# A change to a kernel

A Trainium2 kernel in raw Bass. Each change is traced through the code before it is run; then its result is given, and at the end why.

## The inputs

From the reference program:

~~~python
D_MODEL = 1024
BATCH = 1
SEQ = 512
DEPTH = 2
CTX_LEN = 256
GRID_W = 64
HEAD_DIM = 64
N_HEADS = D_MODEL // HEAD_DIM
CONV_CH = D_MODEL // 2
FOURIER_CH = D_MODEL // 2
FOURIER_GROUP = 64
CONV_WIDTH = 3
WIN_ROWS = 8
WIN_COLS = 16
D_FF = 4 * D_MODEL
N_MOD = 6
EPS = 1e-6
N_META = 16
BLOCK = 128
META_PAD = BLOCK - N_META
ROPE_THETA = 10000.0
NORM_EPS = 1e-6
NEG_INF = -1e30
SWA_HEADS = D_MODEL // (2 * HEAD_DIM)
SWA_KV_HEADS = SWA_HEADS // 4
SWA_GROUP = SWA_HEADS // SWA_KV_HEADS
SWA_WINDOW = 128
SWA_WIDTH = SWA_HEADS * HEAD_DIM
SWA_KV_WIDTH = SWA_KV_HEADS * HEAD_DIM
CONV_CHANNELS = D_MODEL // 2
CONV_WIDTH_2 = 31
CONV_LN_EPS = 1e-5
SB_HEADS = D_MODEL // HEAD_DIM
SB_WIDTH = SB_HEADS * HEAD_DIM
AB_SPLITS = (SWA_WIDTH, SWA_KV_WIDTH, SWA_KV_WIDTH, SWA_WIDTH, 2 * CONV_CHANNELS, CONV_CHANNELS)
AB_IN = sum(AB_SPLITS)
AB_MIX = SWA_WIDTH + CONV_CHANNELS
SB_SPLITS = (SB_WIDTH, SB_WIDTH, SB_WIDTH, SB_WIDTH)
SB_IN = sum(SB_SPLITS)
def setup_inputs(seed=0):
    out = dict(first_inputs(seed))
    for name, value in second_inputs(seed + 1).items():
        if name != "x":
            out[name + "_2"] = value
    return out
def setup_inputs(seed=0):
    import zlib
    import numpy as np
    out = dict(_drawn_inputs(seed))
    spreads = {}
    factors = {'norm_mix_g': 3.977,
     'norm_mlp_g': 17.908,
     'na_q_g': 200.0,
     'na_k_g': 200.0,
     'na_rpb': 200.0,
     'ab_sinks_2': 200.0,
     'ab_conv_ln_b_2': 200.0,
     'meta_tokens_2': 5.068,
     'ab_pre_norm_2': 40.083,
     'ab_conv_b_2': 64.0,
     'ab_conv_ln_g_2': 64.0,
     'ab_post_norm_2': 64.0,
     'sb_pre_norm_2': 56.862,
     'sb_post_norm_2': 64.0,
     'ctx': 6.788,
     'c_ctx': 6.223,
     'na_w_qkv': 5.338,
     'na_w_out': 5.375}
    for name, (base, spread) in spreads.items():
        noise = np.random.default_rng([zlib.crc32(name.encode()), seed]).standard_normal(out[name].shape)
        drawn = base * np.exp(spread * noise) if base else spread * noise
        out[name] = __import__('jax').numpy.asarray(drawn.astype(out[name].dtype))
    for name, factor in factors.items():
        out[name] = (out[name] * factor).astype(out[name].dtype)
    return out
~~~

## The kernel

This version passes the check below. Parts that the changes do not touch are left out, as marked.

~~~python
from contextlib import ExitStack
import numpy as np
import concourse.bass as bass
from concourse import mybir
F32 = mybir.dt.float32
F32R = mybir.dt.float32r
ALU = mybir.AluOpType
ACT = mybir.ActivationFunctionType
AX_X = mybir.AxisListType.X
P = 128
D = 1024
KT_D = D // P
NX = 512
NC = 256
NM = 16
N1 = NX + NC
N2 = NX + NM
HD = 64
# ... lines 19 to 21 left out
D_FF = 4 * D
CHUNKS = D_FF // 512
HALF = D // 2
TAPS = 31
# ... lines 26 to 30 left out
SW = 776
# ... lines 32 to 39 left out
def ada_tiles():
    first = [(("in1", i), 0) for i, n in IN1_ADA.items() for _ in range(n)] + [(("out1", m), 0) for m in range(4) for _ in range(2)]
# ... lines 42 to 54 left out
def _order():
# ... lines 56 to 59 left out
    for layer in range(2):
# ... lines 61 to 71 left out
    def down(layer, c):
        for i in range(4):
            t(("down", layer, c, i))
    for layer in range(2):
# ... lines 76 to 107 left out
TILE = {key: i for i, key in enumerate(TILES)}
# ... lines 109 to 115 left out
def _groups():
    g = GROUPS.append
    def norm(r):
# ... lines 119 to 152 left out
    def down(layer, c):
# ... lines 154 to 203 left out
GROUP = {key: i for i, key in enumerate(GROUPS)}
# ... lines 205 to 208 left out
NH = (NX + NM) // 2
# ... lines 210 to 217 left out
def conv_plan():
    plan, done, spare = [[] for _ in range(26)], [0] * 4, 0.0
    for i in range(26):
        ready = [j for j in range(4) if i >= 2 * j + 2 and done[j] < TAPS]
        spare += 5.83 - 1.2 - 0.75 * (i < 8 and i % 2 or 9 <= i < 14) - 0.9 * (9 <= i < 14) if 2 <= i < 22 else 0
        n = 10 ** 6 if i == 25 else 4 if i >= 22 else int(spare / 0.77)
        while n > 0 and ready:
# ... lines 225 to 230 left out
            ready = [j for j in ready if done[j] < TAPS]
    return plan
CONV_PLAN = conv_plan()
VEC = {}
def _vec():
    at = 0
# ... lines 237 to 243 left out
CON = {}
def _con():
    at = 0
# ... lines 247 to 257 left out
def build(nc, stream, xT, ctxT, metaT, vecs, consts, d64, ropes, rpb, out):
    with ExitStack() as ctx:
        def sb(name, shape, dt=F32, scope=ctx):
            return scope.enter_context(nc.sbuf_tensor(name, shape, dt))
        def sem(name):
            return ctx.enter_context(nc.semaphore(name))
        def sems(name, n):
            return [sem(f"{name}{i}") for i in range(n)]
        XT = sb("XT", [P, KT_D, N1])
# ... lines 267 to 269 left out
        S = sb("S", [P, 4 * SW])
# ... lines 271 to 278 left out
        S0, S1, S2, S3 = (S[:, i * SW:(i + 1) * SW] for i in range(4))
        def v(name, j=None, n=1):
            at, width = VEC[name]
            return vec[:, at:at + width] if j is None else vec[:, at + j:at + j + n]
        def c_(name):
            at, width = CON[name]
            return con[:, at:at + width]
        with ExitStack() as s:
# ... lines 287 to 296 left out
            GH1 = sb("GH1", [P, KT_D, N1], F32R, s)
# ... lines 298 to 300 left out
            GL1 = sb("GL1", [P, KT_D, N1], F32R, s)
# ... lines 302 to 342 left out
        with ExitStack() as s:
            HH4 = sb("HH4", [P, KT_D, N2], F32R, s)
            HL4 = sb("HL4", [P, KT_D, N2], F32R, s)
            QR = sb("QR", [P, 4, N2], F32, s)
            KR = sb("KR", [P, 2, N2], F32, s)
# ... lines 348 to 352 left out
            SGA = sb("SGA", [P, 4, N2], F32, s)
            SGB = sb("SGB", [P, 4, N2], F32, s)
# ... lines 355 to 380 left out
        ps = ctx.enter_context(nc.psum_tensor("ps", [P, 8, 512], F32))
        def pair(g):
            q, kind = g % 4, GROUPS[g][0]
            flat = ps[:, 2 * q:2 * q + 2, :].rearrange("p b n -> p (b n)")
            half2 = kind in ("in3", "rot", "out3", "k4")
            return flat[:, 512 - N2 // 2:512 + N2 // 2] if half2 else flat
# ... lines 387 to 425 left out
        def sem(name):
            return ctx.enter_context(nc.semaphore(name))
# ... lines 428 to 445 left out
        ps_free = sems("ps_free", 4)
# ... lines 447 to 454 left out
        cond_zero = sem("cond_zero")
        cond_mul = sem("cond_mul")
# ... lines 457 to 462 stand in the diff
        h_ready = sem("h_ready")
        zpad_set = sem("zpad_set")
# ... lines 465 to 529 left out
        y_sq = sem("y_sq")
        y_sq_used = sem("y_sq_used")
        post_rstd = sem("post_rstd")
# ... lines 533 to 539 left out
        def turn(index, q=None, step=0):
            return index // 4 if q is None else index // 4 + (step // 4) * q
        def tile_turn(n, q=None, step=0):
            return turn(n - ADA_ALL, q, step)
        NORM_N = [N1, N1, N1, NX, N2, N2]
        NORM_H = [(HH1, HL1), (HH1, HL1), (HH2, HL2), (HH3, HL3), (HH4, HL4), (HH5, HL5)]
        NORM_G = ["gmix0", "gmlp0", "gmix1", "gmlp1", "pre3", "pre4"]
# ... lines 547 to 552 stand in the diff
            return [(t, min(P, n - t * P)) for t in range((n + P - 1) // P)]
        ROOT, RSTD = small[:, 16:22], small[:, 24:30]
        def wait_x(eng, r, j):
            if r == 0:
                eng.wait_ge(x_in, 16)
                eng.wait_ge(ctx_in, 16)
            elif r == 5:
                eng.wait_ge(x_done, j + 1)
            else:
                eng.wait_ge(ps_free[X_GROUP[r](j) % 4], turn(X_GROUP[r](j)) + 1)
            if r == 4:
                eng.wait_ge(meta_in, 16)
        def mod_col(layer, sec, j, e):
            at = 2 * (KT_D * sec + j) + e
            return mod[layer][:, at:at + 1]
        MLP_N = [N1, NX]
        MLP_H = [(HH1, HL1), (HH3, HL3)]
        MLP_T = [2 * 8, 2 * 8]
        MLP_G = [2 * 14, 2 * 12]
# ... lines 572 to 679 left out
        def _(pool):
# ... lines 681 to 699 left out
            def rotate(i):
                g = GROUP["rot", i]
                pool.wait_ge(ps_full[g % 4], turn(g) + 1)
                t, dst = (S0, S1)[i % 2][:, 0:N2], KR[:, 0, :] if i == 0 else QR[:, i - 1, :]
# ... lines 704 to 717 left out
            for k in range(NS):
# ... lines 719 to 721 left out
                nc.gpsimd.tensor_tensor(p, p, r.broadcast_to([P, 2, 512]), ALU.mult).then_inc(p_norm, 1)
# ... lines 723 to 725 left out
            for i in range(5):
                first, n = n, min(TILE["in3", 12 + i], TILE["in3", 2]) + 1
                split_tiles(first, n)
                rotate(i)
            for k in range(NU):
# ... lines 731 to 739 left out
                nc.gpsimd.tensor_tensor(p, p, r, ALU.mult).then_inc(sw_norm, 1)
            between = (TILE["out3", KT_D - 1] + 4) // 4 * 4
            split_tiles(TILE["out3", 2], between)
# ... lines 743 to 747 left out
        def _(act):
            AHEAD = 3
            def upper(n, q=None, st=0, sg=0):
                slot = n % 4
                act.wait_ge(raw_loaded[slot], 16 * tile_turn(n, q, st) + 16)
                if n >= ADA_ALL + 4:
# ... lines 754 to 758 left out
                    elif kind == "g4" or kind in ("q4", "k4") and i:
                        last = ("g", i) if kind == "g4" else ("q" if kind == "q4" else "k1", i - 1)
                        act.wait_ge(side_full, SIDE_AT[last] + 1)
                    else:
                        g = last_group(n - 4)
                        act.wait_ge(ps_full[g % 4], turn(g, q, sg) + 1)
                nc.scalar.activation(WH[:, slot, :], raw[:, slot, :], ACT.Copy).then_inc(hi_done[slot], 1)
# ... lines 766 to 768 left out
            def full(g, q=None, sg=0):
                act.wait_ge(ps_full[g % 4], turn(g, q, sg) + 1)
            def free(g, q=None, sg=0):
                act.wait_ge(ps_free[g % 4], turn(g, q, sg) + 1)
# ... lines 773 to 776 left out
            def root(g, n):
                full(g)
                for rows, a, b in token_parts(n):
# ... lines 780 to 791 stand in the diff
                for j in range(squared, KT_D):
                    square(r, j)
                root(GROUP["normc", r], n)
                after_squares()
                for j in range(KT_D):
# ... lines 797 to 799 left out
                    t = (S0, S1)[j % 2]
                    if NORM_MOD[r] is None:
                        nc.scalar.activation(hh[:, j, 0:n], t[:, 0:n], ACT.Copy).then_inc(h_hi, 1)
                        continue
                    layer, sec = NORM_MOD[r]
# ... lines 805 to 809 left out
                    nc.scalar.activation(o, i, ACT.Identity, bias=mod_col(layer, sec, j, 0)).then_inc(h_hi, 1)
            for part, (cols, loaded) in enumerate(((slice(0, NX), x_in), (slice(NX, N1), ctx_in))):
                act.wait_ge(loaded, 16)
                for j in range(KT_D):
                    if j >= 3:
                        act.wait_ge(first_sum[part], j - 2)
                    dst = (S0, S1)[j % 2] if j else S2
                    nc.scalar.activation(dst[:, cols], XT[:, j, cols], ACT.Square).then_inc(first_sq[part], 1)
# ... lines 818 to 820 left out
            for i in range(16):
                ahead(TILE["in1", i])
                g = GROUP["in1", i]
                if i < 4:
                    full(g)
                    nc.scalar.activation(FT[:, i, :], pair(g)[:, 0:N1], ACT.Copy).then_inc(ps_free[g % 4], 1)
                elif i % 3 == 1:
# ... lines 828 to 833 left out
                    nc.scalar.activation(S0[:, 0:N1], pair(g)[:, 0:N1], ACT.Copy).then_inc(ps_free[g % 4], 1)
                if i >= 4 and i % 3 == 0:
                    j = (i - 4) // 3
                    act.wait_ge(ay_done, j + 1)
                    nc.scalar.activation(GH1[:, j, :], S3[:, 0:N1], ACT.Copy).then_inc(mix_hi, 1)
            for t in range(6):
                g = GROUP["dft1", t]
                full(g)
                nc.scalar.activation(HH1[:].rearrange("p j n -> p (j n)")[:, t * TW:(t + 1) * TW], pair(g),
                                     ACT.Copy).then_inc(u_hi, 1)
# ... lines 844 to 864 left out
            def mlp_up(layer, c, q):
                n, st, sg = MLP_N[layer], MLP_T[layer], MLP_G[layer]
# ... lines 867 to 989 left out
            for i in range(22):
# ... lines 991 to 1004 left out
                elif i >= 14:
                    full(g)
                    dst = SGA[:, i - 14, :] if i < 18 else SGB[:, i - 18, :]
# ... lines 1008 to 1016 left out
                if i == 14:
# ... lines 1018 to 1021 left out
                    nc.scalar.activation(V3m[:], pair(g)[0:NM, NX + P:NX + 2 * P], ACT.Copy).then_inc(ps_free[g % 4], 1)
# ... lines 1023 to 1040 left out
            def sw_pt(k):
# ... lines 1042 to 1046 left out
                nc.scalar.activation(SW_PT[k % 2][0:q, :, 0:n], ps[0:q, 4:6, 0:n], ACT.Copy).then_inc(sw_ptd, 1)
            def sw_upper(b):
                at = slice(b * P, min(b * P + P, N2))
                act.wait_ge(sw_gated, b + 1)
                nc.scalar.activation(HH4[:, 0:4, at], QR[:, :, at], ACT.Copy).then_inc(sw_ahi, 1)
# ... lines 1052 to 1073 left out
            def post(layer):
                n, y, kind = ((N2, Y3, "out3"), (NX, Y5, "out4"))[layer]
                if layer == 0:
                    act.wait_ge(c_ready, 4)
                    act.wait_ge(mix_ready, 8)
# ... lines 1079 to 1093 stand in the diff
            ahead(TILE["q4", 0])
            ahead(TILE["k4", 0])
            full(GROUP["q4", 0])
            nc.scalar.activation(QS4[:, 0, 0, :], pair(GROUP["q4", 0])[:, 0:NX], ACT.Copy, scale=HD ** -0.5).then_inc(qk_hi, 1)
            full(GROUP["k4", 0])
            nc.scalar.activation(KS4[:, 0, 0, :], pair(GROUP["k4", 0]), ACT.Copy).then_inc(qk_hi, 1)
            for w in range(4):
                ahead(TILE["v4", 2 * w])
                for t in range(5):
                    g = GROUP["v4", w, t]
                    full(g)
                    to, of = V4[:, t, 256 * w:256 * w + 256], pair(g)[:, 0:256]
                    if t < 4:
                        nc.scalar.activation(to, of, ACT.Copy).then_inc(ps_free[g % 4], 1)
                    else:
                        nc.scalar.activation(to, of, ACT.Identity, scale=c_("meta")).then_inc(ps_free[g % 4], 1)
# ... lines 1110 to 1120 left out
            def sb_pt(k):
# ... lines 1122 to 1127 left out
                if b:
                    nc.scalar.activation(pt[:, 0:w + P], ps[:, 4 + e, 0:w + P], ACT.Copy).then_inc(pt_done, 2)
                else:
                    nc.scalar.activation(pt[:, 0:w], ps[:, 4 + e, 0:w], ACT.Copy).then_inc(pt_done, 1)
                    nc.scalar.activation(pt[:, w:w + P], sb_meta(k), ACT.Copy).then_inc(pt_done, 1)
            def sb_out(m):
                act.wait_ge(o_gated, m + 1)
                nc.scalar.activation(OH5[:, m, :], GO4[:], ACT.Copy).then_inc(o_hi, 1)
# ... lines 1136 to 1173 left out
        def _(dve):
            def full(g, q=None, sg=0):
                dve.wait_ge(ps_full[g % 4], turn(g, q, sg) + 1)
            def free(g, q=None, sg=0):
                dve.wait_ge(ps_free[g % 4], turn(g, q, sg) + 1)
# ... lines 1179 to 1186 left out
            def ada_products(n, q=None):
                layer, quad, kk, both, to, step = ada_tile(n)
                count = 16 * (n // 2 + 1)
                dve.wait_ge(tile_in[n % 2], count if q is None else count + 16 * 6 * q)
                for k in (2 * kk, 2 * kk + 1):
                    w = ada_ring(n)[:, 512 * (k % 2):512 * (k % 2) + 512]
                    for x in range(1 + both):
# ... lines 1194 to 1197 left out
                        else:
                            earlier = step - both
                            dve.wait_ge(acc_step, earlier if q is None else earlier + 32 * q)
# ... lines 1201 to 1203 left out
            def products_beside(tile):
                for n in range(ADA_0):
                    if ADA_TILES[n][0] == tile:
                        ada_products(n)
# ... lines 1208 to 1213 left out
            def ada_cols(layer, b, q=None):
                at, width = VEC[f"adab{layer}"]
# ... lines 1216 to 1219 left out
                for h in range(2):
# ... lines 1221 to 1223 left out
                    if layer == 0:
                        to, by = (x.rearrange("p (u x e) -> p x u e", u=2, x=4)[:, 2 * h:2 * h + 2] for x in columns(32 + 16 * b, 0, 16))
# ... lines 1226 to 1229 left out
                    to, by = (x.rearrange("p (x e) -> p x e", x=2) for x in columns(8 * b + 4 * h, 8, 4))
                    nc.vector.tensor_tensor(to, sums[:, :, 0:2], by, ALU.add)
                    to, by = (x.rearrange("p (u x e) -> p x u e", u=2, x=4)[:, 2 * h:2 * h + 2, :, 0] for x in columns(32 + 16 * b, 16, 16))
                    nc.vector.tensor_tensor(to, sums[:, :, 2:4], by, ALU.add).then_inc(ps_free[g % 4], 1)
            def first_rows_out(n):
                g = GROUP["adaf", n // 2]
                dve.wait_ge(ada_rowed, n + 1)
                nc.vector.tensor_scalar(first_rows[:, n, :], pair(g)[:, 512 * (n % 2):512 * (n % 2) + 512], 1.0, None,
                                        ALU.mult).then_inc(ada_copied, 1)
            def first_cols(i):
                g = GROUP["adaf", i]
                full(g)
                at = VEC["adab0"][0]
                to, bias = (x.rearrange("p (h s c) -> p h s c", h=2, s=2)[:, :, i, :] for x in (mod[0][:, 0:32], vec[:, at:at + 32]))
                nc.vector.tensor_tensor(to, pair(g)[:, 0:16].rearrange("p (h c) -> p h c", h=2), bias, ALU.add)\
                  .then_inc(ps_free[g % 4], 1)
                free(g)
                half = slice(8 * i, 8 * i + 8)
# ... lines 1248 to 1259 stand in the diff
                    ins = nc.vector.reciprocal(RSTD[0:rows, a:b], ROOT[0:rows, a:b])
                ins.then_inc(done, 1)
            def norm(r):
                n = NORM_N[r]
                hh, hl = NORM_H[r]
                if r:
                    rstd(GROUP["normc", r], n, rstd_done)
                if NORM_MOD[r] is not None:
                    layer, sec = NORM_MOD[r]
                if r == 0:
                    first_cols(0)
                elif NORM_MOD[r] is not None:
                    free(GROUP["adat", layer, {1: 2, 2: 3, 3: 3}[r], 1])
                    nc.vector.scalar_tensor_tensor(amul[:], mod[layer][:, 16 * (sec + 1):16 * (sec + 2)], 1.0,
                                                   v(NORM_G[r]), ALU.add, ALU.mult).then_inc(amul_done, 1)
# ... lines 1275 to 1293 left out
                for j in range(KT_D):
# ... lines 1295 to 1302 left out
                    if NORM_MOD[r] is None:
                        nc.vector.scalar_tensor_tensor(t[:, 0:n], XT[:, j, 0:n], v(NORM_G[r], j), pair(g)[:, 0:n],
                                                       ALU.mult, ALU.mult).then_inc(tn_done, 1)
                    else:
                        if n > NX:
                            nc.vector.scalar_tensor_tensor(t[:, NX:n], XT[:, j, NX:n], amul[:, 2 * j + 1:2 * j + 2],
                                                           pair(g)[:, NX:n], ALU.mult, ALU.mult)
                        nc.vector.scalar_tensor_tensor(t[:, 0:NX], XT[:, j, 0:NX], amul[:, 2 * j:2 * j + 1],
                                                       pair(g)[:, 0:NX], ALU.mult, ALU.mult).then_inc(tn_done, 1)
                    if r == 0 and j == 2:
                        first_rows_out(2)
                    if j and (r, j) != (0, 4):
                        lower(j - 1)
# ... lines 1316 to 1321 stand in the diff
                    nc.vector.scalar_tensor_tensor(XT[:, m, NX:n], pair(g)[:, NX:n], mod_col(layer, sec, m, 1),
                                                   XT[:, m, NX:n], ALU.mult, ALU.add)
                x, y = XT[:, m, 0:NX], pair(g)[:, 0:NX]
                if order:
                    x, y = grid(x), na_order(y)
                nc.vector.scalar_tensor_tensor(x, y, mod_col(layer, sec, m, 0), x, ALU.mult, ALU.add)\
# ... lines 1328 to 1333 stand in the diff
                        sums_out(0, 3)
                    if kind == "out1" and m == 6:
                        ada_cols(0, 3)
                    if m >= 2:
                        norm_sum(r, m - 1)
                norm_sum(r, KT_D - 1)
            for part, cols in enumerate((slice(0, NX), slice(NX, N1))):
                for j in range(1, KT_D):
# ... lines 1342 to 1344 left out
                    nc.vector.tensor_tensor(S2[:, cols], S2[:, cols], (S0, S1)[j % 2][:, cols], ALU.add).then_inc(first_sum[part], 1)
# ... lines 1346 to 1349 left out
            for at in (0, NX + 1, N1 + 2):
                nc.vector.memset(S1[:, at:at + 1], 0.0).then_inc(zpad_set, 1)
            for i in range(16):
                g = GROUP["in1", i]
                j = (i - 4) // 3
                if i >= 4 and i % 3 == 2:
# ... lines 1356 to 1368 left out
                    for tap in (1, 2):
                        dve.wait_ge(conv_step, 3 * j + tap)
                        nc.vector.scalar_tensor_tensor(S2[:, 0:w], S1[:, 2 - tap:w + 2 - tap], v("conv3", 4 * tap + j),
                                                       S2[:, 0:w], ALU.mult, ALU.add).then_inc(conv_step, 1)
# ... lines 1373 to 1424 left out
            def mlp_up(layer, c, q):
                n = MLP_N[layer]
                hh, hl = hid(layer, c)
                for i in range(4):
# ... lines 1429 to 1432 left out
                    t, s = (S0, S1)[i % 2][:, 0:n], (S2, S3)[i % 2][:, 0:n]
                    nc.vector.tensor_tensor(s, t, t, ALU.mult).then_inc(hid_sq, 1)
# ... lines 1435 to 1438 left out
                    if layer == 0:
                        if c == 0 and i == 0:
                            dve.wait_ge(mod_zero, 1)
                        for j in range(1 + c % 2):
# ... lines 1443 to 1448 stand in the diff
                    if layer == 0 and c % 2 == 0 and m == 3:
# ... lines 1450 to 1457 stand in the diff
                n = NX if i < 8 else N1
                g = GROUP["qksum", i]
                free(g)
# ... lines 1461 to 1463 left out
                dst = (QT1 if i < 8 else KT1)[:, i % 8, 0:n]
                nc.vector.scalar_tensor_tensor(dst, QK_RAW[i % 3][:, 0:n], qg8[:] if i < 8 else v("kg"), S3[:, 0:n],
                                               ALU.mult, ALU.mult).then_inc(qk_done, 1)
# ... lines 1467 to 1485 left out
            def na_scores(k):
# ... lines 1487 to 1491 left out
                nc.vector.tensor_tensor(s, s, NA_MASKED[m % 2][:, :, ::-1, NA_KIND[t], ::-1], ALU.add).then_inc(s_biased, 1)
# ... lines 1493 to 1532 left out
            def rotate(i):
                g = GROUP["rot", i]
                dst = KR[:, 0, :] if i == 0 else QR[:, i - 1, :]
# ... lines 1536 to 1587 left out
            def sw_scores(k):
# ... lines 1589 to 1593 left out
                else:
# ... lines 1595 to 1597 left out
                    nc.vector.tensor_tensor(s, s, mask, ALU.add).then_inc(sw_masked, 1)
# ... lines 1599 to 1605 left out
            def sw_gate(b):
# ... lines 1607 to 1610 left out
                nc.vector.tensor_tensor(QR[:, :, at], o, SGA[:, :, at], ALU.mult).then_inc(sw_gated, 1)
# ... lines 1612 to 1616 left out
            for k in range(NU + 5):
# ... lines 1618 to 1635 left out
                if k == 5:
                    lower_tile(TILE["out3", 1])
# ... lines 1638 to 1642 left out
            sw_lower(3)
            sw_lower(4)
            pw_lower(3)
# ... lines 1646 to 1655 stand in the diff
                def add(m):
                    dve.wait_ge(post_t, KT_D + m + 1)
                    nc.vector.tensor_tensor(XT[:, m, 0:n], XT[:, m, 0:n], y[:, m, 0:n], ALU.add).then_inc(x_done_odd, 1)
                for m in range(KT_D):
                    nc.vector.scalar_tensor_tensor(y[:, m, 0:n], y[:, m, 0:n], v(gain, m), pair(g)[:, 0:n], ALU.mult, ALU.mult)\
                      .then_inc(post_t, 1)
                    if layer == 0 and m >= 3:
                        norm_sum(5, m - 2)
                    if layer == 1 and m >= 2 and m % 2 == 0:
                        add(m - 1)
# ... lines 1666 to 1675 left out
            nc.vector.scalar_tensor_tensor(QS4[:, 0, 1, :], pair(g)[:, 0:NX], HD ** -0.5, QS4[:, 0, 0, :].bitcast(F32),
                                           ALU.mult, ALU.subtract).then_inc(ps_free[g % 4], 1)
# ... lines 1678 to 1683 left out
            def sb_mask(k):
                dve.wait_ge(s_full, NS + k + 1)
                s = sb_scores(k)[:, 0:P]
                nc.vector.tensor_tensor(s, s, c_("sbmask"), ALU.add).then_inc(s_biased, 1)
            def sb_weights(k):
# ... lines 1689 to 1693 left out
                nc.vector.tensor_tensor_scan(SB_CP[:, 1:n + 1], om, om, 1.0, ALU.mult, ALU.bypass).then_inc(sb_scan, 1)
                dve.wait_ge(sb_scan, k + 1)
                a = SB_BETA[k % 4][:, 0:n]
                nc.vector.tensor_tensor(a, a, SB_CP[:, 0:n], ALU.mult).then_inc(p_norm, 1)
            def sb_gate(m):
# ... lines 1699 to 1702 left out
                nc.vector.tensor_tensor(GO4[:], ps[:, 6, :], GS4[:], ALU.mult).then_inc(o_gated, 1)
# ... lines 1704 to 1754 left out
        def _(pe):
            def weights(n, q=None, st=0):
                pe.wait_ge(lo_done[n % 4], tile_turn(n, q, st) + 1)
            def empty(g, q=None, sg=0):
                if g >= 4:
                    pe.wait_ge(ps_free[g % 4], turn(g, q, sg))
            def parts(slot, h):
                return ((WH[:, slot, :], h[0]), (WH[:, slot, :], h[1]), (WL[:, slot, :], h[0]))
            def column_parts(n):
# ... lines 1764 to 1780 stand in the diff
                    weights(tile)
                    empty(g)
                for k in range(KT_D):
                    for x, written, ws in ((h[0], h_hi, (WH, WL)), (h[1], h_ready, (WH,))):
                        between(k, int(x is h[1]))
                        pe.wait_ge(written, KT_D * r + k + 1)
                        for g, tile, n in items:
                            for w in ws:
                                for cols in column_parts(n):
                                    ins = nc.tensor.matmul(pair(g)[:, cols], w[:, tile % 4, k * P:(k + 1) * P], x[:, k, cols],
# ... lines 1791 to 1799 left out
            def token_rstd(gc, g, n, rstd_ready, count, between=lambda: None, summed=lambda t: None):
                empty(gc)
                for t, w in token_tiles(n):
                    summed(t)
                    ins = nc.tensor.matmul(pair(gc)[0:w, t:t + 1], S2[:, t * P:t * P + w], c_("mean")[:, 0:1],
                                           start=True, stop=True)
                ins.then_inc(ps_full[gc % 4], 1)
                between()
                empty(g)
                pe.wait_ge(rstd_ready, count)
                for t, w in token_tiles(n):
                    ins = nc.tensor.matmul(pair(g)[:, t * P:t * P + w], RSTD[0:w, t:t + 1].broadcast_to([w, P]),
# ... lines 1812 to 1819 stand in the diff
            def ada_blocks(o, tiles, half):
                for k in range(4 * half, 4 * half + 4):
                    ins = nc.tensor.matmul(o[32 * (k % 4):32 * (k % 4) + 32], cond[:, k, :],
# ... lines 1823 to 1843 left out
            def ada_sums(layer, b, q=None):
                steps = 32 * (b + 1) + 4 * ADA_0 * layer
                acc = (ada_acc0, ada_acc1)[layer or b == 3]
                for h in range(2):
                    g = GROUP["adas", layer, b, h]
                    empty(g, q, MLP_G[0])
                    pe.wait_ge(acc_step, steps if q is None else steps + 32 * q)
                    for s in range(4):
                        ins = nc.tensor.matmul(pair(g)[32 * s:32 * s + 32, 0:256], c_("first"), acc[:, s, 256 * h:256 * h + 256],
                                               start=True, stop=True)
                    ins.then_inc(ps_full[g % 4], 1)
            def ada_turn(layer, b, q=None):
                for h in range(2):
                    g, rows = GROUP["adat", layer, b, h], GROUP["adas", layer, b, h]
                    empty(g, q, MLP_G[0])
                    pe.wait_ge(ps_free[rows % 4], turn(rows, q, MLP_G[0]) + 1)
# ... lines 1860 to 1908 left out
            for t in range(6):
                g = GROUP["dft1", t]
                empty(g)
                first = 2 * P * (t % 2) + t // 2 if t < 4 else NX + t - 4
# ... lines 1913 to 1925 left out
            for i in range(4):
                tile = TILE["dft", i]
                weights(tile)
                for j in range(4):
                    g = GROUP["dft2", j]
                    n, at, halves = (2 * P, 2 * P * i, (2 * (1 - i), 2 * (1 - i) + 1)) if i < 2 else (P, NX + P * (i - 2), (7 - i,))
                    for h, t in enumerate(halves):
                        for a in range(2):
                            for p, (w, u) in enumerate(parts(tile % 4, U)):
# ... lines 1935 to 1939 left out
                    elif i == 3:
                        ins.then_inc(ps_full[g % 4], 1)
                    elif j == 3:
                        ins.then_inc(dft_used, 1)
# ... lines 1944 to 1950 stand in the diff
                    ada_turn(0, 3)
            norm(1)
            def mlp_up(layer, c, q):
                r = 1 + 2 * layer
                for i in range(4):
                    if c == 0 and i < 2:
                        if i == 0:
                            project_first([(GROUP["up", layer, 0, j], TILE["up", layer, 0, j], MLP_N[layer]) for j in range(2)],
                                        MLP_H[layer], r)
                    else:
                        project(GROUP["up", layer, c, i], TILE["up", layer, c, i], MLP_H[layer], MLP_N[layer],
                                q=q, st=MLP_T[layer], sg=MLP_G[layer])
            def mlp_down(layer, c, q):
                def hidden(k):
                    count = 4 * (CHUNKS * layer + c) + k + 1
                    pe.wait_ge(hid_ready, count if q is None else count + 8 * q)
# ... lines 1967 to 1973 stand in the diff
                        ada_turn(1, c // 2, q)
            mlp_steps(pe, 0, mlp_up, mlp_down)
            norm(2)
            def qk_sum(i):
# ... lines 1978 to 1980 left out
                for x, (sq, written) in enumerate(((SQH, square_hi), (SQL, square_lo))):
# ... lines 1982 to 2023 left out
            def na_pv(k):
# ... lines 2025 to 2030 left out
                for i in range(4):
                    n = (NA_VT[t] + (4, 5))[i]
                    for e in range(2):
                        cols = slice((2 * m + e) * HD, (2 * m + e + 1) * HD)
# ... lines 2035 to 2054 left out
            def sw_item(kind, *at):
                j = SW_AT[(kind, *at)]
                h = at[-1]
                cols = slice(h * NH, h * NH + NH)
# ... lines 2059 to 2066 left out
                for k in range(4):
                    if kind == "pw":
                        first = k * 256 + P * (at[0] % 2)
# ... lines 2070 to 2143 left out
            def sw_pv(k):
# ... lines 2145 to 2148 left out
                if b == 4:
                    for m in range(4):
                        for e in range(2):
                            cols = slice((m // 2) * HD, (m // 2 + 1) * HD)
# ... lines 2153 to 2156 left out
                cols = slice((p // 2) * HD, (p // 2 + 1) * HD)
# ... lines 2158 to 2175 left out
                    sw_item(*item)
            pe.wait_ge(sw_aready, 5)
            pe.wait_ge(mix_ready, 8)
# ... lines 2179 to 2187 stand in the diff
            project_first([(GROUP["q4", 0], TILE["q4", 0], NX), (GROUP["k4", 0], TILE["k4", 0], N2)], H5, 5)
            for w in range(4):
                values("v4", H5, w, N2)
            def sb_side(j, blocks):
# ... lines 2192 to 2196 left out
                cols = {"k0": slice(0, NH), "k1": slice(NH, N2)}.get(kind, slice(0, NX))
# ... lines 2198 to 2239 left out
            def sb_pv(j):
# ... lines 2241 to 2244 left out
                for i in range(5 - b):
                    for e in range(2):
                        cols = slice((2 * m + e) * HD, (2 * m + e + 1) * HD)
# ... lines 2248 to 2265 left out
def shape_constants():
    f = np.float32
    con = {"ident": np.eye(P), "mean": np.full((P, P), 1.0 / D), "lnmean": np.full((P, P), 1.0 / HALF),
# ... lines 2269 to 2271 left out
           "first": np.tile(np.arange(32)[None, :] == 0, (P, 1)).astype(float),
# ... lines 2273 to 2282 left out
    for kind, t in ((0, 0), (1, 1), (2, 3)):
# ... lines 2284 to 2300 left out
    for n, halves, first in ((NX, 2, 0), (NC, 1, 2)):
        t = n - 1 - np.arange(n)
        a = 2 * np.pi * (np.outer(t, t[:n // 2]) % n) / n
        both = np.stack([np.cos(a), -np.sin(a)], 1) * n ** -0.5
# ... lines 2305 to 2309 left out
def kernel(**inputs):
# ... lines 2311 to 2319 left out
        kind, i = key[0], key[-1]
# ... lines 2321 to 2331 left out
        if kind in ("q1", "k1", "v1"):
# ... lines 2333 to 2337 left out
        if kind in ("q4", "k4", "v4", "g4"):
            return columns(a["sb_w_in_2"][0], 8 * "qkvg".index(kind[0]) + i)
        return columns(a[{"out1": "ab_w_out", "out2": "na_w_out", "out3": "ab_w_out_2", "out4": "sb_w_out_2"}[kind]][0], i)
    def col(x):
        return x.reshape(-1, P).T
    def twice(x):
        return np.repeat(col(x), 2, axis=1)
# ... lines 2345 to 2372 left out
~~~

## The check

Each version is built for the chip and then run in the instruction-level simulator with its race detector on. The run must end, and the outputs must be finite and agree with the reference within bounds. A version can fail by a data race, a semaphore race, a deadlock, NaN or inf, wrong values, a read of memory that it has not written, or a refusal by the build. The simulator fills memory that was never written with NaN and refuses most reads of bytes that still belong to an earlier tile.

## Change 1, to the kernel above

~~~diff
--- before.py
+++ after.py
@@ -457,6 +457,10 @@
         amul_done = sem("amul_done")
         sq_done = sem("sq_done")
         sq_used = sem("sq_used")
+        half_full = sem("half_full")
+        half_x = sem("half_x")
+        half_sq = sem("half_sq")
+        half_sum = sem("half_sum")
         rstd_done = sem("rstd_done")
         tn_done = sem("tn_done")
         h_hi = sem("h_hi")
@@ -547,6 +551,10 @@
         NORM_MOD = [(0, 0), (0, 3), (1, 0), (1, 3), None, None]
         X_GROUP = [None, lambda j: GROUP["out1", j], lambda j: GROUP["down", 0, CHUNKS - 1, j],
                    lambda j: GROUP["out2", j], lambda j: GROUP["down", 1, CHUNKS - 1, j], None]
+        CUT = {"out1": NX, "down0": NX, "down1": NX // 2, "out3": N2 // 2, "out4": NX // 2}
+        REST_AT = {"out1": NX, "down0": NX, "down1": NX, "out3": N2 // 2, "out4": NX}
+        HALF_AT = {kind: i + 1 for i, kind in enumerate(CUT)}
+        NORM_LAST = {1: "out1", 2: "down0", 4: "down1"}
         def token_parts(n):
             return [(P, 0, n // P)] + ([(n % P, n // P, n // P + 1)] if n % P else [])
         def token_tiles(n):
@@ -780,12 +788,16 @@
                     ins = nc.scalar.activation(ROOT[0:rows, a:b], pair(g)[0:rows, a:b], ACT.Sqrt, bias=c_("eps")[0:rows])
                 ins.then_inc(ps_free[g % 4], 1)
             def square(r, j):
-                n = NORM_N[r]
-                wait_x(act, r, j)
+                n, first = NORM_N[r], 0
+                dst = (S0, S1)[j % 2] if j else S2
                 if j >= 3:
                     act.wait_ge(sq_used, 7 * (r - 1) + j - 2)
-                dst = (S0, S1)[j % 2] if j else S2
-                nc.scalar.activation(dst[:, 0:n], XT[:, j, 0:n], ACT.Square).then_inc(sq_done, 1)
+                if j == KT_D - 1 and r in NORM_LAST:
+                    first = CUT[NORM_LAST[r]]
+                    act.wait_ge(half_x, HALF_AT[NORM_LAST[r]])
+                    nc.scalar.activation(dst[:, 0:first], XT[:, j, 0:first], ACT.Square).then_inc(half_sq, 1)
+                wait_x(act, r, j)
+                nc.scalar.activation(dst[:, first:n], XT[:, j, first:n], ACT.Square).then_inc(sq_done, 1)
             def norm(r, squared=0, after_squares=lambda: None, amid_rows=lambda: None):
                 n = NORM_N[r]
                 hh = NORM_H[r][0]
@@ -1079,15 +1091,22 @@
                 for m in range(KT_D):
                     ahead(TILE[kind, m])
                     g = GROUP[kind, m]
-                    full(g)
-                    nc.scalar.activation(y[:, m, 0:n], pair(g)[:, 0:n], ACT.Copy).then_inc(ps_free[g % 4], 1)
-                    free(g)
+                    first, dst = 0, (S0, S1)[m % 2] if m else S2
                     if m >= 3:
                         act.wait_ge(y_sq_used, 7 * layer + m - 2)
-                    elif m == 0:
+                    if m == KT_D - 1:
+                        first = CUT[kind]
+                        act.wait_ge(half_full, HALF_AT[kind])
+                        nc.scalar.activation(y[:, m, 0:first], pair(g)[:, 0:first], ACT.Copy).then_inc(half_x, 1)
+                        act.wait_ge(half_x, HALF_AT[kind])
+                        nc.scalar.activation(dst[:, 0:first], y[:, m, 0:first], ACT.Square).then_inc(half_sq, 1)
+                    full(g)
+                    at = first and REST_AT[kind]
+                    nc.scalar.activation(y[:, m, first:n], pair(g)[:, at:at + n - first], ACT.Copy).then_inc(ps_free[g % 4], 1)
+                    free(g)
+                    if m == 0:
                         act.wait_ge(sw_aready if layer == 0 else o_ready, 5 if layer == 0 else 8 + 8)
-                    nc.scalar.activation(((S0, S1)[m % 2] if m else S2)[:, 0:n], y[:, m, 0:n], ACT.Square)\
-                      .then_inc(y_sq, 1)
+                    nc.scalar.activation(dst[:, first:n], y[:, m, first:n], ACT.Square).then_inc(y_sq, 1)
                 root(GROUP["postc", layer], n)
             post(0)
             norm(5)
@@ -1248,12 +1267,23 @@
                 nc.vector.scalar_tensor_tensor(amul[:, half], mod[0][:, 16:32][:, half], 1.0, v("gmix0")[:, half],
                                                ALU.add, ALU.mult).then_inc(amul_done, 1)
                 dve.wait_ge(amul_done, i + 1)
-            def norm_sum(r, j):
+            def norm_sum(r, j, first=0):
                 n = NORM_N[r]
                 dve.wait_ge(sq_done, KT_D * (r - 1) + j + 1)
                 if j >= 2:
                     dve.wait_ge(sq_used, 7 * (r - 1) + j - 1)
-                nc.vector.tensor_tensor(S2[:, 0:n], S2[:, 0:n], (S0, S1)[j % 2][:, 0:n], ALU.add).then_inc(sq_used, 1)
+                nc.vector.tensor_tensor(S2[:, first:n], S2[:, first:n], (S0, S1)[j % 2][:, first:n], ALU.add)\
+                  .then_inc(sq_used, 1)
+            def half_norm_sum(r):
+                to = slice(0, CUT[NORM_LAST[r]])
+                dve.wait_ge(half_sq, HALF_AT[NORM_LAST[r]])
+                dve.wait_ge(sq_used, 7 * (r - 1) + KT_D - 2)
+                nc.vector.tensor_tensor(S2[:, to], S2[:, to], S1[:, to], ALU.add).then_inc(half_sum, 1)
+            def half_x_update(g, kind, layer, sec):
+                to = slice(0, CUT[kind])
+                dve.wait_ge(half_full, HALF_AT[kind])
+                nc.vector.scalar_tensor_tensor(XT[:, KT_D - 1, to], pair(g)[:, to], mod_col(layer, sec, KT_D - 1, 0),
+                                               XT[:, KT_D - 1, to], ALU.mult, ALU.add).then_inc(half_x, 1)
             def rstd(g, n, done):
                 free(g)
                 for rows, a, b in token_parts(n):
@@ -1316,6 +1346,11 @@
                 lower(KT_D - 1)
                 dve.wait_ge(h_ready, KT_D * r + KT_D)
                 nc.vector.sem_inc(ps_free[g % 4], 1)
+            def rest_x_update(g, m, layer, sec, kind, n):
+                full(g)
+                first, at = CUT[kind], REST_AT[kind]
+                nc.vector.scalar_tensor_tensor(XT[:, m, first:n], pair(g)[:, at:at + n - first], mod_col(layer, sec, m, int(first == NX)),
+                                               XT[:, m, first:n], ALU.mult, ALU.add).then_inc(ps_free[g % 4], 1)
             def x_update(g, m, layer, sec, n, q=None, sg=0, order=False):
                 full(g, q, sg)
                 if n > NX:
@@ -1328,6 +1363,15 @@
                   .then_inc(ps_free[g % 4], 1)
             def mixer_out(kind, layer, r, n, order=False):
                 for m in range(KT_D):
+                    if kind in CUT and m == KT_D - 1:
+                        g = GROUP[kind, m]
+                        norm_sum(r, m - 1)
+                        half_x_update(g, kind, layer, 2)
+                        half_norm_sum(r)
+                        rest_x_update(g, m, layer, 2, kind, n)
+                        products_beside((kind, m))
+                        norm_sum(r, m, CUT[kind])
+                        return
                     x_update(GROUP[kind, m], m, layer, 2, n, order=order)
                     products_beside((kind, m))
                     if kind == "out1" and m == 5:
@@ -1443,6 +1487,14 @@
                             ada_products(chunk_ada(c) + (1 + c % 2) * i + j, q)
             def mlp_down(layer, c, q):
                 for m in range(KT_D):
+                    if (c, m) == (CHUNKS - 1, KT_D - 1):
+                        g, r, kind = GROUP["down", layer, c, m], 2 + 2 * layer, f"down{layer}"
+                        norm_sum(r, m - 1)
+                        half_x_update(g, kind, layer, 5)
+                        rest_x_update(g, m, layer, 5, kind, MLP_N[layer])
+                        half_norm_sum(r)
+                        norm_sum(r, m, CUT[kind])
+                        return
                     x_update(GROUP["down", layer, c, m], m, layer, 5, MLP_N[layer], q, MLP_G[layer])
                     if layer == 0 and c % 2 == 0 and m == 1:
                         sums_out(1, c // 2, q)
@@ -1450,8 +1502,6 @@
                         ada_cols(1, c // 2, q)
                     if c == CHUNKS - 1 and m >= 2:
                         norm_sum(2 + 2 * layer, m - 1)
-                if c == CHUNKS - 1:
-                    norm_sum(2 + 2 * layer, KT_D - 1)
             mlp_steps(dve, 0, mlp_up, mlp_down)
             norm(2)
             def qk_norm(i):
@@ -1646,10 +1696,17 @@
             def post(layer):
                 n, y, gain = ((N2, Y3, "post3"), (NX, Y5, "post4"))[layer]
                 for m in range(1, KT_D):
-                    dve.wait_ge(y_sq, KT_D * layer + m + 1)
+                    first = 0
                     if m >= 2:
                         dve.wait_ge(y_sq_used, 7 * layer + m - 1)
-                    nc.vector.tensor_tensor(S2[:, 0:n], S2[:, 0:n], (S0, S1)[m % 2][:, 0:n], ALU.add).then_inc(y_sq_used, 1)
+                    if m == KT_D - 1:
+                        kind = ("out3", "out4")[layer]
+                        first = CUT[kind]
+                        dve.wait_ge(half_sq, HALF_AT[kind])
+                        nc.vector.tensor_tensor(S2[:, 0:first], S2[:, 0:first], S1[:, 0:first], ALU.add).then_inc(half_sum, 1)
+                    dve.wait_ge(y_sq, KT_D * layer + m + 1)
+                    nc.vector.tensor_tensor(S2[:, first:n], S2[:, first:n], (S0, S1)[m % 2][:, first:n], ALU.add)\
+                      .then_inc(y_sq_used, 1)
                 rstd(GROUP["postc", layer], n, post_rstd)
                 g = GROUP["post", layer]
                 full(g)
@@ -1764,17 +1821,22 @@
                 if n == N2:
                     return slice(0, N2 // 2), slice(N2 // 2, N2)
                 return (slice(0, NX), slice(NX, n)) if n > NX else (slice(0, n),)
-            def project(g, tile, h, n, depth=KT_D, width=P, col=0, ready=None, q=None, st=0, sg=0):
+            def project(g, tile, h, n, depth=KT_D, width=P, col=0, ready=None, q=None, st=0, sg=0, cut=None):
                 weights(tile, q, st)
                 empty(g, q, sg)
-                for k in range(depth):
-                    if ready is not None:
-                        ready(k)
-                    for i, (w, x) in enumerate(parts(tile % 4, h)):
-                        lhs = w[:, k * width + col:k * width + col + P]
-                        first, last = k == 0 and i == 0, k == depth - 1 and i == 2
-                        for cols in column_parts(n):
-                            ins = nc.tensor.matmul(pair(g)[:, cols], lhs, x[:, k, cols], start=first, stop=last)
+                to = 0 if cut is None else REST_AT[cut] - CUT[cut]
+                for some in [column_parts(n)] if cut is None else [[slice(0, CUT[cut])], [slice(CUT[cut], n)]]:
+                    for k in range(depth):
+                        if ready is not None:
+                            ready(k)
+                        for i, (w, x) in enumerate(parts(tile % 4, h)):
+                            lhs = w[:, k * width + col:k * width + col + P]
+                            first, last = k == 0 and i == 0, k == depth - 1 and i == 2
+                            for cols in some:
+                                at = cols if cut is None or cols.start == 0 else slice(cols.start + to, cols.stop + to)
+                                ins = nc.tensor.matmul(pair(g)[:, at], lhs, x[:, k, cols], start=first, stop=last)
+                    if cut is not None and some[0].start == 0:
+                        ins.then_inc(half_full, 1)
                 ins.then_inc(ps_full[g % 4], 1)
             def project_first(items, h, r, between=lambda k, part: None):
                 for g, tile, n in items:
@@ -1812,8 +1874,14 @@
                                            c_("ident")[0:w, 0:w], start=True, stop=True)
                 ins.then_inc(ps_full[g % 4], 1)
             def norm(r):
-                pe.wait_ge(sq_used, 7 * (r - 1) + 7)
-                token_rstd(GROUP["normc", r], GROUP["norm", r], NORM_N[r], rstd_done, r + 1)
+                def summed(t):
+                    if r in NORM_LAST:
+                        if t == 0:
+                            pe.wait_ge(half_sum, HALF_AT[NORM_LAST[r]])
+                        if t != CUT[NORM_LAST[r]] // P:
+                            return
+                    pe.wait_ge(sq_used, 7 * (r - 1) + 7)
+                token_rstd(GROUP["normc", r], GROUP["norm", r], NORM_N[r], rstd_done, r + 1, summed=summed)
             def first_summed(t):
                 if t in (0, NX // P):
                     pe.wait_ge(first_sum[t // (NX // P)], KT_D - 1)
@@ -1944,7 +2012,7 @@
             def mixed(k):
                 pe.wait_ge(mix_ready if k < 4 else dft_ready, k % 4 + 1)
             for m in range(KT_D):
-                project(GROUP["out1", m], TILE["out1", m], (GH1, GL1), N1, ready=mixed if m == 0 else None)
+                project(GROUP["out1", m], TILE["out1", m], (GH1, GL1), N1, ready=mixed if m == 0 else None, cut="out1" if m == KT_D - 1 else None)
                 if m == 5:
                     ada_sums(0, 3)
                 if m == 6:
@@ -1967,7 +2035,8 @@
                 for m in range(KT_D):
                     project(GROUP["down", layer, c, m], TILE["down", layer, c, m // 2], hid(layer, c), MLP_N[layer],
                             depth=4, width=256, col=P * (m % 2), ready=hidden if m == 0 else None,
-                            q=q, st=MLP_T[layer], sg=MLP_G[layer])
+                            q=q, st=MLP_T[layer], sg=MLP_G[layer],
+                            cut=f"down{layer}" if (c, m) == (CHUNKS - 1, KT_D - 1) else None)
                     if layer == 0 and c % 2 == 0 and m == 1:
                         ada_sums(1, c // 2, q)
                     if layer == 0 and c % 2 == 0 and m == 3:
@@ -2179,9 +2248,13 @@
             def post(layer):
                 n, kind, h = ((N2, "out3", H4), (NX, "out4", (OH5, OL5)))[layer]
                 for m in range(KT_D):
-                    project(GROUP[kind, m], TILE[kind, m], h, n)
-                pe.wait_ge(y_sq_used, 7 * layer + 7)
-                token_rstd(GROUP["postc", layer], GROUP["post", layer], n, post_rstd, layer + 1)
+                    project(GROUP[kind, m], TILE[kind, m], h, n, cut=kind if m == KT_D - 1 else None)
+                def summed(t):
+                    if t == 0:
+                        pe.wait_ge(half_sum, HALF_AT[kind])
+                    if t == CUT[kind] // P:
+                        pe.wait_ge(y_sq_used, 7 * layer + 7)
+                token_rstd(GROUP["postc", layer], GROUP["post", layer], n, post_rstd, layer + 1, summed=summed)
             post(0)
             norm(5)
             H5 = (HH5, HL5)
~~~

### Trace

1. Hunks in order.
- Four new semaphores: `half_full`, `half_x`, `half_sq`, `half_sum`.
- `CUT`, `REST_AT`, `HALF_AT`, `NORM_LAST`. `HALF_AT` is out1=1, down0=2, down1=3, out3=4, out4=5. `CUT` is 512, 512, 256, 264, 256. `REST_AT` is 512, 512, 512, 264, 512.
- ACT `square`: the j=7 square is split at `CUT` for r=1,2,4. It touches S1, XT[:,7], `half_x`, `half_sq`.
- ACT `post`: the m=7 copy and square are split, and the `y_sq_used` wait moves earlier. It touches y, S1, `pair(g)`.
- DVE: `norm_sum` gains `first`; `half_norm_sum` and `half_x_update` are new.
- DVE: `rest_x_update` is new and increments `ps_free`.
- DVE `mixer_out`: a new m=7 branch for out1.
- DVE `mlp_down`: a new branch at (c,m)=(7,7), and the trailing `norm_sum(…,7)` is removed.
- DVE `post`: the m=7 sum is split.
- PE `project`: with `cut`, two accumulation groups, and `half_full` on the end of the first.
- PE `norm` and `post`: the waits move into `summed(t)`. Three callers pass `cut`.

2. Counts. Each new semaphore has one increment per kind.
- `half_full` comes from PE in the order out1, down0, down1, out3, out4. out2 is not in `CUT`.
- `half_x` comes from DVE for 1 to 3 and from ACT for 4 and 5. ACT has waited `half_x` 3 in `square(4,7)` before `post(0)`, so value 4 can only be its own copy.
- `half_sq` is ACT only and `half_sum` is DVE only, both in that order.
- `sq_done`, `sq_used`, `y_sq`, `y_sq_used` and `ps_free` keep one increment per j or m.
- `mlp_steps` is left out. The old `if c == CHUNKS - 1` shows c is a Python value there. How often chunk 7 runs is not printed; the new calls omit q as the removed `norm_sum` did.

3. PSUM banks. Can the early reader meet TensorE in one bank? The Trainium skill, "PSUM — Partial Sum Buffer", says two engines on one bank and quadrant collide even at different columns.
- out1 and down0: the first half is flat 0:512 (bank 2q). The rest is 512:768 (bank 2q+1), with `to`=0.
- down1 and out4: the first half is 0:256. `to`=256 moves the rest to 512:768, bank 2q+1. The readers use `at`=512 with n−first=256, which matches.
- out3: `half2` makes `pair` flat 248:776. Columns 0:264 are flat 248:512 and columns 264:528 are flat 512:776, so the split falls on the bank edge.
- Each half opens with `start=first` in its own bank, so no written-bits are shared.
- The `half_full` increment sits on the matmul itself, and that page states matmuls complete in program order. The second bank belongs to the pair that `empty(g)` freed.

4. Values. `rest_x_update` uses `int(first == NX)`. That is 1 for the context columns of out1 and down0, and 0 for down1 columns 256:512, which matches `x_update`.
- For r=4, n=528: the rest square covers 256:528, including the meta columns, behind `wait_x` with `meta_in`.
- `half_norm_sum` reads S1, which is `(S0, S1)[7 % 2]`. No new operand type appears.

5. ACT `square(r,7)`. S1 was last read by `norm_sum(r,5)`, and the wait `sq_used` 7(r−1)+5 comes first.
- The XT[:,7,0:first] read follows `half_x`. The rest read follows `ps_free` from `rest_x_update`.
- Is pair(g) released before the half read ends? In `mixer_out`, DVE waits `half_sq` 1 before `rest_x_update`, and ACT raised that only after `half_x` 1.
- In `mlp_down`, `rest_x_update` directly follows `half_x_update` on the same queue, on disjoint XT columns and a different bank. The skill's PSUM page gives the VectorE queue as strict FIFO. ACT also waits both signals.

6. DVE sums for r=1.
- `norm_sum(1,6)` waits `sq_done` 7 and `sq_used` 5, then raises `sq_used` to 6.
- `half_norm_sum` waits `sq_used` 6 before it reads S2[0:512]. `norm_sum(1,7,512)` waits `sq_used` 6 and `sq_done` 8.
- The old loop ran `norm_sum` for j=1..6 at m=2..7; the new branch issues j=6 first. Does ACT's square j=6 need anything later? It needs `ps_free` of m=6 and `sq_used` 4, both issued earlier, so no cycle forms.
- `products_beside((out1,7))` is kept. The skipped `mlp_down` tail at c=7 (odd) held only `norm_sum`.

7. PE `norm(r)`.
- r=1: t=0 waits `half_sum` 1 and tiles 0..3 read S2[0:512]. t=4 equals 512//128 and waits `sq_used` 7.
- r=4: t=2 waits `sq_used` 28, and tiles 3 and 4 follow it.
- r=3 and r=5 wait `sq_used` on every tile, with the old value.
- out3: 264//128=2. Tiles 0 and 1 read 0:256, inside 0:264. Tile 2 (256:384) has both waits behind it.
- pair(gc) is guarded by `empty(gc)`, and `root` waits `full`.

8. ACT `post`, m=7.
- `y_sq_used` 7·layer+5 frees S1. The copy of y[:,7,0:first] is followed by a wait on `half_x` before the square, which closes the same-engine read-after-write.
- The rest square follows `free(g)`.
- The earlier `y_sq_used` wait at m≥3 needs only DVE sums that depend on older `y_sq`.
- y is now written at m=7 after `half_full` rather than `full(g)`. Copies m=0..6 into the same tensor came earlier still.
- The m=0 wait on `sw_aready`/`o_ready` stays.

9. DVE `post`, m=7. The wait `y_sq_used` 7·layer+6 comes before both adds, so both S2 updates follow the m=6 add. The half add waits `half_sq` 4 or 5; the rest waits `y_sq` 8 or 16.

10. Later writers of S1 and S2. The half add signals only `half_sum`. Does the next writer have that order?
- PE waits `half_sum` at t=0 before the `normc`/`postc` matmuls.
- ACT's `root` waits `full` of that group, and DVE's `rstd` waits `free` after it. The `norm` rows that rewrite S0/S1 come after `rstd`.
- In `mlp_down`, DVE reads S1[0:first] while ACT writes S1[first:n], which are disjoint columns.
- Lines 867 to 989, where the callers of `square` sit, are left out; the split stays inside the function.

11. Weighing. No step reached a fault. The counts agree per kind, the halves lie in separate banks, and every new read has a wait on its writer. The riskiest new access is the early read of `pair(g)[:, 0:first]` while TensorE writes the rest. It is closed by `REST_AT` and `to` placing the rest in bank 2q+1, and by the `half_full` wait. The remaining risk lies in the unprinted `mlp_steps` loop. The forecast is a pass.

Verdict before the run: it passes the check (chance of passing: 77 in 100).

### Result

The version passed the check. It also gave the right result on a Trainium2 chip.

## Why change 1 passed

A near version failed with a data race:

~~~text
PsumBankConflict: PSUM bank conflict (core 0): DVE READ(ps) and the earlier PE WRITE(ps) both use PSUM bank 6, partitions 0-31, and nothing orders them: the earlier instruction is PE instruction #8416 and engine DVE is only synchronized with PE instructions through #8404.
Prior Instruction I-14225 :  PE Matmult out=[dt.float32@ps_set+3328:[[4096, 128], [1, 256]]] in=[dt.float32r@GH3_set+3840:[[4096, 128], [1, 256]], dt.float32r@WL_set+3968:[[4096, 128], [1, 128]]] start_tensor_calc=False stop_tensor_calc=True tile_size=(128, 128) tile_position=(0, 0)  update:S[ps_full3]++1
[cut]
~~~

From that version to this one (the hunks that bear on the fault; 2 others are left out):

~~~diff
--- before.py
+++ after.py
@@ -553,4 +553,5 @@
                    lambda j: GROUP["out2", j], lambda j: GROUP["down", 1, CHUNKS - 1, j], None]
         CUT = {"out1": NX, "down0": NX, "down1": NX // 2, "out3": N2 // 2, "out4": NX // 2}
+        REST_AT = {"out1": NX, "down0": NX, "down1": NX, "out3": N2 // 2, "out4": NX}
         HALF_AT = {kind: i + 1 for i, kind in enumerate(CUT)}
         NORM_LAST = {1: "out1", 2: "down0", 4: "down1"}
@@ -1101,5 +1102,6 @@
                         nc.scalar.activation(dst[:, 0:first], y[:, m, 0:first], ACT.Square).then_inc(half_sq, 1)
                     full(g)
-                    nc.scalar.activation(y[:, m, first:n], pair(g)[:, first:n], ACT.Copy).then_inc(ps_free[g % 4], 1)
+                    at = first and REST_AT[kind]
+                    nc.scalar.activation(y[:, m, first:n], pair(g)[:, at:at + n - first], ACT.Copy).then_inc(ps_free[g % 4], 1)
                     free(g)
                     if m == 0:
@@ -1345,7 +1347,8 @@
                 dve.wait_ge(h_ready, KT_D * r + KT_D)
                 nc.vector.sem_inc(ps_free[g % 4], 1)
-            def rest_x_update(g, m, layer, sec, first, n):
+            def rest_x_update(g, m, layer, sec, kind, n):
                 full(g)
-                nc.vector.scalar_tensor_tensor(XT[:, m, first:n], pair(g)[:, first:n], mod_col(layer, sec, m, int(first == NX)),
+                first, at = CUT[kind], REST_AT[kind]
+                nc.vector.scalar_tensor_tensor(XT[:, m, first:n], pair(g)[:, at:at + n - first], mod_col(layer, sec, m, int(first == NX)),
                                                XT[:, m, first:n], ALU.mult, ALU.add).then_inc(ps_free[g % 4], 1)
             def x_update(g, m, layer, sec, n, q=None, sg=0, order=False):
@@ -1489,5 +1492,5 @@
                         norm_sum(r, m - 1)
                         half_x_update(g, kind, layer, 5)
-                        rest_x_update(g, m, layer, 5, CUT[kind], MLP_N[layer])
+                        rest_x_update(g, m, layer, 5, kind, MLP_N[layer])
                         half_norm_sum(r)
                         norm_sum(r, m, CUT[kind])
@@ -1822,5 +1825,6 @@
                 weights(tile, q, st)
                 empty(g, q, sg)
-                for some in [column_parts(n)] if cut is None else [[slice(0, cut)], [slice(cut, n)]]:
+                to = 0 if cut is None else REST_AT[cut] - CUT[cut]
+                for some in [column_parts(n)] if cut is None else [[slice(0, CUT[cut])], [slice(CUT[cut], n)]]:
                     for k in range(depth):
                         if ready is not None:
@@ -1830,6 +1834,7 @@
                             first, last = k == 0 and i == 0, k == depth - 1 and i == 2
                             for cols in some:
-                                ins = nc.tensor.matmul(pair(g)[:, cols], lhs, x[:, k, cols], start=first, stop=last)
-                    if some[-1].stop == cut:
+                                at = cols if cut is None or cols.start == 0 else slice(cols.start + to, cols.stop + to)
+                                ins = nc.tensor.matmul(pair(g)[:, at], lhs, x[:, k, cols], start=first, stop=last)
+                    if cut is not None and some[0].start == 0:
                         ins.then_inc(half_full, 1)
                 ins.then_inc(ps_full[g % 4], 1)
@@ -2032,5 +2037,5 @@
                             depth=4, width=256, col=P * (m % 2), ready=hidden if m == 0 else None,
                             q=q, st=MLP_T[layer], sg=MLP_G[layer],
-                            cut=CUT[f"down{layer}"] if (c, m) == (CHUNKS - 1, KT_D - 1) else None)
+                            cut=f"down{layer}" if (c, m) == (CHUNKS - 1, KT_D - 1) else None)
                     if layer == 0 and c % 2 == 0 and m == 1:
                         ada_sums(1, c // 2, q)
@@ -2244,5 +2249,5 @@
                 n, kind, h = ((N2, "out3", H4), (NX, "out4", (OH5, OL5)))[layer]
                 for m in range(KT_D):
-                    project(GROUP[kind, m], TILE[kind, m], h, n, cut=CUT[kind] if m == KT_D - 1 else None)
+                    project(GROUP[kind, m], TILE[kind, m], h, n, cut=kind if m == KT_D - 1 else None)
                 def summed(t):
                     if t == 0:
~~~

The weak place is the early read of `pair(g)[:, to]` in `half_x_update`. It waits only on `half_full`, so TensorE is still writing the rest. The Trainium skill, "PSUM — Partial Sum Buffer", gives the rule: two engines on one bank and quadrant collide even at different columns. The message applies it.

For out1 and down0 the cut is 512, and for out3 the shifted `pair` puts column 264 at flat 512; these already fell on a bank edge. For down1 and out4 the cut is 256 of 512 columns, the middle of a bank. `to = 0 if cut is None else REST_AT[cut] - CUT[cut]` gives 256 and moves the rest to `pair(g)` columns 512:768, the other bank. The readers follow with `pair(g)[:, at:at + n - first]`.

The near version wrote `pair(g)[:, cols]` unshifted. Its matmul writes 256 columns at `ps_set+3328`, which is 6·512+256, the upper half of bank 6. It raises `ps_full3`, so it ends the rest group. DVE was ordered only through #8404; 8416−8404 is 12, the `depth=4` × 3 matmuls of down1's rest. The message is cut before it names the reader, but the one printed DVE read of this pair that waits on `half_full` alone is `half_x_update` for down1. The out4 read on ScalarE had the same layout there; no run shows it.

The trace in hindsight. Step 3 decided it: "`to`=256 moves the rest to 512:768, bank 2q+1" closes the conflict that the near version met in bank 6. Its bank numbers, and the counts of steps 2, 6, 7 and 9, hold on a recount. Step 10 is wrong in one detail: it places the callers of `square` in the omitted lines 867 to 989, but one caller is printed, the loop `for j in range(squared, KT_D):` in ScalarE's `norm`.

Steps 2 and 11 rested on the unprinted `mlp_steps`, and step 10 on any further callers of `square` in the omitted lines. The passing run settles those doubts: the `HALF_AT` values 2 and 3 were met without a semaphore race or a hang.

To carry over. When a matmul output is split by columns, on the same partitions, so that a reader starts on the first part early, compute the flat PSUM column of every cut: if nothing orders the writes of the other part against that reader, that part must lie in another bank than the part being read, and the later readers must use the moved offset.
